# A change to a kernel

A Trainium2 kernel in raw Bass. Each change is traced through the code before it is run; then its result is given, and at the end why.

## The inputs

From the reference program:

~~~python
D_MODEL = 1024
BATCH = 1
SEQ = 256
DEPTH = 2
A_HEADS = 4
A_DK = 64
A_DV = 64
B_HEADS = 8
B_GROUPS = 2
B_HPG = B_HEADS // B_GROUPS
B_DH = 64
C_HEADS = 4
C_DH = 64
MIX_WIDTH = A_HEADS * A_DV + B_HEADS * B_DH + C_HEADS * C_DH
D_FF = 4 * D_MODEL
ROPE_THETA = 500000.0
ROT_DIM = B_DH // 4
EPS = 1e-6
NEG_BIG = -1e30
POS_BIG = 1e30
TINY = 1e-30
HGRN_CHUNK = 64
CMP_BLOCK = 32
CMP_STRIDE = 16
CMP_HIDDEN = 128
SEL_BLOCK = 64
SEL_TOPK = 16
WINDOW = 512
NSA_QBLOCK = 64
FOX_QBLOCK = 128
IN_SPLIT = (
    A_HEADS * A_DK, A_HEADS * A_DK, A_HEADS * A_DV, A_HEADS * A_DV,
    B_HEADS * B_DH,
    B_GROUPS * B_DH, B_GROUPS * B_DH,
    B_GROUPS * B_DH, B_GROUPS * B_DH,
    B_GROUPS * B_DH, B_GROUPS * B_DH,
    3 * B_HEADS,
    C_HEADS * C_DH, C_HEADS * C_DH, C_HEADS * C_DH, C_HEADS,
)
IN_WIDTH = sum(IN_SPLIT)
CTX_LEN = 256
GRID_W = 64
HALF = 0.5
D_FF_2 = 2816
N_ADA = 9
CONV_CH = 384
CONV_K = 31
N_HEADS = 8
Q_LORA = 384
KV_LORA = 256
QK_NOPE = 64
def setup_inputs(seed=0):
    out = dict(first_inputs(seed))
    for name, value in second_inputs(seed + 1).items():
        if name != "x":
            out[name + "_2"] = value
    return out
def setup_inputs(seed=0):
    import zlib
    import numpy as np
    out = dict(_drawn_inputs(seed))
    spreads = {}
    factors = {'norm1_g': 2.701,
     'hgrn_lb_logits': 4.128,
     'hgrn_onorm_g': 7.458,
     'nsa_qn_g': 8.0,
     'nsa_kn_g': 8.0,
     'nsa_cmp_pos': 8.0,
     'fox_qn_g': 8.0,
     'fox_kn_g': 8.0,
     'fox_fb': 54.104,
     'ctx_2': 8.0,
     'c_ctx_2': 3.484,
     'b_ada_2': 5.036,
     'g_ffn1_2': 8.0,
     'g_mix_2': 8.0,
     'b_dw_2': 63.257,
     'ln_g_conv_2': 64.0,
     'ln_b_conv_2': 64.0,
     'b_pw_conv_2': 50.68,
     'g_qnorm_2': 8.0,
     'w_uq_2': 4.855,
     'g_kvnorm_2': 8.0,
     'b_fourier_2': 57.067,
     'b_bgate_2': 41.358,
     'g_ffn2_2': 8.0,
     'g_final_2': 7.745}
    for name, (base, spread) in spreads.items():
        noise = np.random.default_rng([zlib.crc32(name.encode()), seed]).standard_normal(out[name].shape)
        drawn = base * np.exp(spread * noise) if base else spread * noise
        out[name] = jnp.asarray(drawn.astype(out[name].dtype))
    for name, factor in factors.items():
        out[name] = (out[name] * factor).astype(out[name].dtype)
    return out
~~~

## The kernel

This version passes the check below. Parts that the changes do not touch are left out, as marked.

~~~python
from contextlib import ExitStack
import numpy as np
import concourse.bass as bass
from concourse import mybir
F32 = mybir.dt.float32
U32 = mybir.dt.uint32
F32R = mybir.dt.float32r
ALU = mybir.AluOpType
ACT = mybir.ActivationFunctionType
AX_X = mybir.AxisListType.X
P = 128
D = 1024
KT = D // P
T = 256
TT = T // P
DEPTH = 2
# ... lines 17 to 26 left out
FF2 = 22
# ... lines 28 to 37 left out
class Product:
    def __init__(self, chunk, group, n, tiles, split, split0):
        self.chunk, self.group, self.n, self.tiles, self.cpg = chunk, group, n, tiles, len(tiles)
        self.split, self.split0 = split, split0
class Segment:
    def __init__(self, pattern, chunk, times, at):
        self.pattern, self.chunk, self.times, self.at = pattern, chunk, times, at
class Group:
    def __init__(self, m, at, i, per):
        self.m, self.at, self.i, self.per = m, at, i, per
class Unit:
    def __init__(self, kind, tt, h=0, g=0, hh=0, tile0=0, first=True, last=True):
        self.kind, self.tt, self.h, self.g, self.hh, self.tile0 = kind, tt, h, g, hh, tile0
        self.first, self.last, self.lo = first, last, hh * DH
SLOTS = 4
SLOT_TILES = 8
def stream_plan():
    plan, chunk, group, split0 = {}, 0, 0, 0
    order = []
    for l in range(DEPTH):
        order += [("in_t", l, 18, (8,), ()), ("in_a", l, 7, (8,), ()), ("cmp", l, 2, (8,) * 4, ()),
# ... lines 59 to 70 stand in the diff
        split0 += n * len(split)
        if name not in ("ada", "uv"):
            group += n
    return plan
PLAN = stream_plan()
def period(chunks):
    return next(n for n in range(2, 2 * SLOTS + 1, 2) if n * chunks % SLOTS == 0)
def segments():
    out, seen, pos = [], {}, 0
    for lin in PLAN.values():
        pattern = lin.tiles if len(set(lin.tiles)) > 1 else lin.tiles[:1]
        times = lin.n * lin.cpg // len(pattern)
        if out and out[-1].pattern == pattern:
            out[-1].times += times
        else:
            out.append(Segment(pattern, pos, times, dict(seen)))
        for w in pattern:
            seen[w] = seen.get(w, 0) + times
        pos += times * len(pattern)
# ... lines 90 to 98 left out
    at, out = 0, {}
# ... lines 100 to 111 left out
def shape_constants():
# ... lines 113 to 171 left out
    row, col = np.repeat(np.arange(T // 64), 64), np.tile(np.arange(64), T // 64)
    ang = np.concatenate([row[None] * inv[:, None]] * 2 + [col[None] * inv[:, None]] * 2, 0).astype(np.float32)
# ... lines 174 to 179 left out
        for name, (at, n) in at_of.items():
# ... lines 181 to 214 left out
        for name, (at, n) in at_of.items():
# ... lines 216 to 218 left out
def tiles(w):
# ... lines 220 to 228 left out
def pack_stream(a):
# ... lines 230 to 237 left out
    for l in range(DEPTH):
        w = a["w_in"][l]
        for lo, hi in ((256, 512), (0, 256), (1792, 1920), (2048, 2176), (1024, 1536), (2328, 2840),
                       (1536, 1792), (768, 1024)):
            halves(tiles(w[:, lo:hi]), 8)
        halves(tiles(np.concatenate([w[:, 2304:2328], w[:, 3096:3100]], 1)), 8)
        for lo, hi in ((512, 768), (1920, 2048), (2176, 2304), (2840, 3096)):
            halves(tiles(w[:, lo:hi]), 8)
        for which in range(2):
            t = a["nsa_cmp_w1"][l, which].reshape(CMP_L, DH, P).transpose(1, 0, 2)
# ... lines 248 to 250 left out
        halves(tiles(a["w_ada_2"][l]), 8)
        halves(tiles(a["w_o"][l]), 8)
        halves(tiles(a["w_up"][l]), 8)
        halves(tiles(a["w_down"][l]), 8)
# ... lines 255 to 258 left out
    for l in range(DEPTH):
        pairs(tiles(a["w1_ffn1_2"][l]), tiles(a["w3_ffn1_2"][l]))
        halves(tiles(a["w2_ffn1_2"][l]), 8)
        w = a["w_in_2"][l]
        pairs(tiles(w[:, 0:384]), tiles(w[:, 384:768]))
        halves(tiles(w[:, 1152:1408]), 8)
        halves(tiles(place(w[:, 1408:1440], NOPE)), 8)
        halves(tiles(w[:, 768:1152]), 8)
        halves(tiles(w[:, 1440:1952]), 8)
        uq = a["w_uq_2"][l].reshape(384, QH, QK)
        ukv = a["w_ukv_2"][l].reshape(256, QH, NOPE + 64)
        for h in range(QH):
            halves(tiles(place(uq[:, h], 0)), 3)
        for h in range(QH):
            halves(tiles(place(ukv[:, h, :NOPE], 0)), 2)
        v = ukv[:, :, NOPE:].reshape(2, P, 4, P).transpose(1, 0, 2, 3)
        put(v.reshape(P, 8, P))
        gate = tiles(a["w_bgate_2"][l])
        pw, four, om = (tiles(a[n][l]) for n in ("w_pw_conv_2", "w_fourier_2", "w_o_mla_2"))
# ... lines 278 to 280 left out
        halves(tiles(a["w_out_2"][l]), 8)
        pairs(tiles(a["w1_ffn2_2"][l]), tiles(a["w3_ffn2_2"][l]))
        halves(tiles(a["w2_ffn2_2"][l]), 8)
# ... lines 284 to 286 left out
class Semaphores:
    def __init__(self, sem):
# ... lines 289 to 295 left out
        self.normed = sem("normed")
# ... lines 297 to 350 left out
        self.c_ms = sem("c_ms")
        self.c_rs = sem("c_rs")
        self.c_n = sem("c_n")
        self.q_rot = sem("q_rot")
        self.q_done = sem("q_done")
        self.kr_rot = sem("kr_rot")
        self.kr_done = sem("kr_done")
        self.v_done = sem("v_done")
        self.f_mm = sem("f_mm")
        self.f_sb = sem("f_sb")
        self.sig_g = sem("sig_g")
        self.silu = sem("silu")
        self.padded = sem("padded")
        self.final = sem("final")
        self.ada_row = sem("ada_row")
        self.ada_t = sem("ada_t")
        self.ada_out = sem("ada_out")
        self.w_hi = sem("w_hi")
        self.w_lo = sem("w_lo")
# ... lines 370 to 375 stand in the diff
        def sb(name, shape, dt=F32):
            at = free[0]
            free[0] += -(-4 * int(np.prod(shape[1:])) // 32) * 32
            assert free[0] <= nc.sbuf_usable_end, name
            return nc.alloc_sbuf_tensor_at(name, shape, dt, offset=at)
        def sem(name):
            return stack.enter_context(nc.semaphore(name))
        ring = sb("ring", [P, SLOTS, SLOT_TILES * P])
        w_hi = sb("w_hi", [P, 2, SLOT_TILES * P], F32R)
        w_lo = sb("w_lo", [P, 2, SLOT_TILES * P], F32R)
        res = sb("res", [P, KT, 2 * T])
        hn_hi = sb("hn_hi", [P, KT, 2 * T], F32R)
        hn_lo = sb("hn_lo", [P, KT, 2 * T], F32R)
        hid = sb("hid", [P, FF2 * 2 * T])
        work = sb("work", [P, 14336])
        con0 = sb("con0", [P, CONST_SETS[0][1]])
        con12 = sb("con12", [P, max(CONST_SETS[1][1], CONST_SETS[2][1])])
        par0 = sb("par0", [P, PARAM_SETS[0][1]])
        par12 = sb("par12", [P, max(PARAM_SETS[1][1], PARAM_SETS[2][1])])
# ... lines 395 to 398 left out
        hid2 = hid[:, :].rearrange("p (m t) -> p m t", t=2 * T)
        sq = work[:, 4096:8192].rearrange("p (m t) -> p m t", t=2 * T)
        bank = [stack.enter_context(nc.psum_tensor(f"bank{b}", [P, 512], F32)) for b in range(8)]
# ... lines 402 to 415 left out
        limit = sum(x.n * x.cpg for x in PLAN.values()) if 2 in blocks else PLAN["ffn1", 0].chunk
# ... lines 417 to 473 left out
        def turns(eng, lin, tail=0):
            per = period(lin.cpg)
            first = per if lin.chunk < SLOTS else 0
            end = (lin.n - tail) // per
            if end - first // per < 2:
                for m in range(lin.n):
                    yield Group(m, m, 0, per)
                return
            for m in range(first):
                yield Group(m, m, 0, per)
            with eng.Fori(first // per, end) as i:
                for j in range(per):
                    yield Group(i * per + j, j, i, per)
            for m in range(end * per, lin.n):
                yield Group(m, m, 0, per)
# ... lines 489 to 494 left out
        def split_number(lin, g, j):
            return lin.split0 + g.at * len(lin.split) + j + g.i * (g.per * len(lin.split))
        def split_high(act, lin, g, j):
            n_split = len(lin.split)
            at = Group(g.m, g.at + j // n_split, g.i, g.per)
            c = lin.split[j % n_split]
            slot, number = slot_of(lin, at, c), split_number(lin, g, j)
            even = (lin.split0 + g.at * n_split + j) % 2
            wait_weights(act, lin, at, c)
            if not (isinstance(number, int) and number < 2):
                act.wait_ge(s.lo_used, number)
            w = lin.tiles[c] * P
            act.activation(w_hi[:, even, 0:w], ring[:, slot, 0:w], ACT.Copy).then_inc(s.w_hi, 1)
        def split_low(eng, lin, g, j):
            n_split = len(lin.split)
            at = Group(g.m, g.at + j // n_split, g.i, g.per)
            c = lin.split[j % n_split]
            slot = slot_of(lin, at, c)
            even = (lin.split0 + g.at * n_split + j) % 2
            number = split_number(lin, g, j)
            eng.wait_ge(s.w_hi, number + 1)
            w = lin.tiles[c] * P
            eng.tensor_tensor(w_lo[:, even, 0:w], ring[:, slot, 0:w], w_hi[:, even, 0:w].bitcast(F32),
                              ALU.subtract).then_inc(s.w_lo, 1)
        def first_split(split, eng, lin):
            split(eng, lin, Group(0, 0, 0, period(lin.cpg)), 0)
        def splits_ahead(split, eng, lin, g, following=None):
            n_split = len(lin.split)
            for j in range(1, n_split + 1):
                if not isinstance(g.m, int) or g.m * n_split + j < lin.n * n_split:
                    split(eng, lin, g, j)
            if following is not None and isinstance(g.m, int) and g.m == lin.n - 1:
# ... lines 527 to 546 stand in the diff
        def wait_banks(pe, lin, g):
            before = (lin.group + g.at) // 2 + g.i * (g.per // 2)
            if not (isinstance(before, int) and before == 0):
                pe.wait_ge(drained[parity(lin, g)], before)
        def wait_products(eng, lin, g):
            c = lin.cpg - 1
            eng.wait_ge(used[slot_of(lin, g, c)], turn_of(lin, g, c) + 1)
        def wait_drained(eng, lin, m):
            n = lin.group + m
            eng.wait_ge(drained[n % 2], n // 2 + 1)
        def wait_all_drained(eng, lin):
            for m in range(max(lin.n - 2, 0), lin.n):
                wait_drained(eng, lin, m)
        cs = conds[:, :].rearrange("p (k c) -> p k c", c=2)
        ADA_QUADS = 72 // 4
        def modulation(l):
            return mods[:, l, :].rearrange("p (n k c) -> p n k c", n=9, k=8)
        def ada_bank(l, q):
            return bank[1 + 2 * ((ADA_QUADS * l + q) % 2)]
        def ada_pe(pe, l, step):
            lin = PLAN["ada", l]
            for m in range(2 * step, min(2 * step + 2, lin.n)):
# ... lines 569 to 572 left out
                for k in range(KT):
                    mm = pe.matmul(ada_bank(l, q)[0:2, (m % 4) * P:(m % 4 + 1) * P], cs[:, k, :],
                                   ring[:, slot_of(lin, g, 0), k * P:(k + 1) * P], start=(k == 0), stop=(k == KT - 1))
# ... lines 576 to 582 left out
        def ada_act(act, l, step):
            q = (step - 2) // 2
            if step % 2 == 0 and 0 <= q < ADA_QUADS:
# ... lines 586 to 589 left out
                act.activation(ada_row[0:2, :], ada_bank(l, q)[0:2, :], ACT.Copy).then_inc(s.ada_row, 1)
# ... lines 591 to 601 left out
        OUT_LINS = [(a, l) for l in range(DEPTH) for a in ("wo", "down")] + [
            (a, l) for l in range(DEPTH) for a in ("ffn1_out", "mix_out", "ffn2_out")]
        def norm_width(n):
            return T if n < 2 * DEPTH or n >= LAST_NORM - 1 else 2 * T
        def is_split(n):
            return 2 * DEPTH <= n < LAST_NORM - 1
        def norm_act(act, n):
            w = norm_width(n)
# ... lines 610 to 613 left out
            if is_split(n):
                l, which = divmod(n - 2 * DEPTH, 3)
                for k in range(KT):
                    act.wait_ge(s.norm_value, KT * (n - 2 * DEPTH) + k + 1)
                    for c in range(w // T):
                        t = slice(c * T, (c + 1) * T)
                        last = act.activation(hn_hi[:, k, t], sq[:, k, t], ACT.Identity,
                                              bias=modulation(l)[:, SHIFT[which], k, c:c + 1])
                    last.then_inc(s.norm_hi, 1)
        def norm_pe(pe, n):
            w = norm_width(n)
            pe.wait_ge(s.squares, KT * (n + 1))
            pe.matmul(bank[7][:, 0:w], ones_d, sumsq[:, 0:w], start=True, stop=True).then_inc(s.mean_sq, 1)
        def norm_low(dve, n, k):
            w = norm_width(n)
            dve.wait_ge(s.norm_hi, KT * (n - 2 * DEPTH) + k + 1)
            l, which = divmod(n - 2 * DEPTH, 3)
            for c in range(w // T):
                t = slice(c * T, (c + 1) * T)
# ... lines 633 to 640 stand in the diff
            for tt in range(TT):
                for g in range(2):
                    for hh in range(2):
                        tile0 = 2 * g
                        for kind in ("cmp", "slc", "win"):
                            out.append(Unit(kind, tt, g=g, hh=hh, tile0=tile0,
                                                       first=kind == "cmp", last=kind == "win"))
                for hh in range(2):
                    out.append(Unit("fox", tt, hh=hh))
            base, obase = l * len(out), l * sum(x.last for x in out)
            o = 0
            for n, x in enumerate(out):
                x.u, x.o, x.l = base + n, obase + o, l
                x.keys = N_CMP if x.kind == "cmp" else T
                o += x.last
            return out
        N_UNITS1 = DEPTH * len(units_block1(0))
        N_OUTS1 = DEPTH * sum(x.last for x in units_block1(0))
        def scores(x):
# ... lines 660 to 662 left out
        def unit_scores(pe, x):
# ... lines 664 to 667 left out
            for j in range(2):
                if x.kind == "mla":
                    pass
                dst = scores(x)[:, j * x.keys:(j + 1) * x.keys]
                if x.kind == "fox":
                    mm = pe.matmul(dst, qkn[rows, 6 + j, q0:q0 + P], qkn[rows, 8 + j, :], start=True, stop=False)
                    for st in range(TT):
                        mm = pe.matmul(dst, fa[:, st, 2 * j + x.hh, q0:q0 + P], gtk[:, st, :],
                                       start=False, stop=(st == TT - 1))
                else:
                    key = kcb[rows, x.g * N_CMP:(x.g + 1) * N_CMP] if x.kind == "cmp" else \
                        kd[rows, x.g, 0 if x.kind == "slc" else 1, :]
                    mm = pe.matmul(dst, qr[rows, x.tile0 + j, q0:q0 + P], key, start=True, stop=True)
# ... lines 681 to 693 left out
        def unit_values(pe, x):
# ... lines 695 to 698 left out
            for j in range(2):
                dst = bank[7][head_cols(x), j * P:(j + 1) * P]
                for k in range(kt):
# ... lines 702 to 707 left out
                    mm = pe.matmul(dst, v, p_t, start=(x.first and j == 0 and k == 0),
# ... lines 709 to 719 left out
        def unit_mask(dve, x):
# ... lines 721 to 725 left out
            dst = sm[:, x.u % 2, 0:n].rearrange("p (j k) -> p j k", j=2)
# ... lines 727 to 730 left out
            dve.scalar_tensor_tensor(out=dst, in0=src, scalar=1.0 if x.kind == "fox" else DH ** -0.5, in1=add,
                                     op0=ALU.mult, op1=ALU.add)
            dve.drain()
            dve.tensor_reduce(mx[:, 2 * (x.u % 2):2 * (x.u % 2) + 2], dst, AX_X, ALU.max)
# ... lines 735 to 737 left out
        def unit_norm(dve, x):
# ... lines 739 to 753 left out
            if x.kind != "fox":
                br = ("cmp", "slc", "win").index(x.kind)
# ... lines 756 to 780 left out
        def unit_copy(act, x):
# ... lines 782 to 786 left out
            act.activation(pt[0:kw, x.u % 2, 0:n], bank[6][0:kw, 0:n], ACT.Copy).then_inc(s.att_c, 1)
        def unit_out(act, x):
# ... lines 789 to 793 left out
            act.activation(mixt[head_cols(x), m0:m0 + 2, t0:t0 + P],
                           bank[7][head_cols(x), 0:2 * P].rearrange("p (j q) -> p j q", j=2),
                           ACT.Copy).then_inc(s.att_o, 1)
# ... lines 797 to 813 left out
        def hg_pe(pe, l):
# ... lines 815 to 835 left out
            for kt in range(2):
                for hh in range(2):
                    rows, c0 = slice(hh * DH, hh * DH + DH), 128 + (2 * kt + hh) * DH
                    for tt in range(TT):
                        dst = bank[4][rows, kt * T + tt * P:kt * T + (tt + 1) * P]
                        pe.matmul(dst, vtok[:, tt, c0:c0 + DH], scores_hg[:, hh, kt * 2 + tt, :],
                                  start=True, stop=(tt == 0), skip_group_check=True)
                        if tt == 1:
                            mm = pe.matmul(dst, vtok[:, 0, c0:c0 + DH], scores_far[:, hh, kt, :],
# ... lines 845 to 851 left out
        def hg_dve(dve, l):
# ... lines 853 to 885 left out
            for n, L in enumerate(steps):
                ada_dve(dve, l, MIX_STEPS + n)
                dve.drain()
                if L is None:
                    take(n - 1)
                    continue
                if L == "far":
# ... lines 893 to 895 left out
                    dve.tensor_tensor(e[:, :, 0, :], end(0), v[:, :, 0, :], ALU.subtract)
                    dve.tensor_tensor(e[:, :, 1, :], end(1), v[:, :, 1, :], ALU.subtract)
# ... lines 898 to 901 left out
                else:
# ... lines 903 to 905 left out
                    dve.tensor_tensor(el, mid, gl, ALU.subtract)
                    if L == HG_CHUNK:
                        dve.tensor_copy(er, gr).then_inc(s.hg_g, 1)
                    else:
                        dve.tensor_tensor(er, gr, mid, ALU.subtract).then_inc(s.hg_g, 1)
# ... lines 911 to 913 left out
                if L == "far":
                    kl, ql = [t.rearrange("p (k h t) -> p k h t", k=2, h=2)[:, :, i, :] for t, i in ((kc, 0), (q8, 1))]
                    eh = ee.rearrange("p (k h t) -> p k h t", k=2, h=2)
                    dst = qk.rearrange("p (k h t) -> p k h t", k=2, h=2)
                    el, er, dl, dr = eh[:, :, 0, :], eh[:, :, 1, :], dst[:, :, 0, :], dst[:, :, 1, :]
# ... lines 919 to 925 left out
            dve.scalar_tensor_tensor(out=gg, in0=bank[4][:, :], scalar=param(f"onorm@{l}"), in1=ee,
                                     op0=ALU.mult, op1=ALU.mult)
            dve.tensor_tensor(sg, proj_b[:, 16 * T:18 * T], sga, ALU.mult)
            dve.drain()
            dve.tensor_tensor(mix_b[:, 0:2 * T], gg, sg, ALU.mult).then_inc(s.mixa, 1)
        def hg_act(act, l):
            act.wait_ge(s.hg_f, l + 1)
            act.activation(ee, ee, ACT.Ln)
            act.activation(gg, gg, ACT.Ln).then_inc(s.hg_ln, 1)
            for n in range(HG_STEPS - 1):
                ada_act(act, l, MIX_STEPS + n)
                u = l * (HG_STEPS - 1) + n
                act.wait_ge(s.hg_g, u + 1)
                act.activation(ee, ee, ACT.Exp).then_inc(s.hg_e, 1)
            act.wait_ge(s.hg_o, l + 1)
            act.activation(ee, bank[4][:, :], ACT.Square).then_inc(s.hg_osq, 1)
            act.wait_ge(s.hg_oms, l + 1)
            act.activation(qk, bank[5][:, :], ACT.Ln, bias=eps_col)
            act.drain()
# ... lines 945 to 951 stand in the diff
                if g.at == 0 and c == 0:
                    wait_normed(pe, norm, k)
                mm = pe.matmul(dst, ring[:, slot_of(lin, g, c), k * P:(k + 1) * P], sq[:, k, 0:w],
                               start=(k == 0), stop=(k == KT - 1))
            mm.then_inc(used[slot_of(lin, g, c)], 1)
        def dense_t(pe, lin, norm):
            w = norm_width(norm)
# ... lines 959 to 967 stand in the diff
                                   x(row), start=(row == 0), stop=(row == last))
                    row += 1
                mm.then_inc(used[slot_of(lin, g, c)], 1)
        def block1_pe(pe, l):
            norm_pe(pe, 2 * l)
            dense_t(pe, PLAN["in_t", l], 2 * l)
            lin = PLAN["in_a", l]
            for g in turns(pe, lin):
                wait_banks(pe, lin, g)
                wait_weights(pe, lin, g, 0)
                for tt in range(TT):
                    q = slice(tt * P, (tt + 1) * P)
                    for k in range(KT):
                        mm = pe.matmul(bank[2 * parity(lin, g)][:, q], sq[:, k, q],
                                       ring[:, slot_of(lin, g, 0), k * P:(k + 1) * P],
                                       start=(k == 0), stop=(k == KT - 1))
                mm.then_inc(used[slot_of(lin, g, 0)], 1)
            pe.wait_ge(s.hn_sq, l + 1)
# ... lines 986 to 1000 left out
            for g in turns(pe, lin):
                wait_banks(pe, lin, g)
                pe.wait_ge(s.blocks, 2 * l + g.m + 1)
                for c in range(4):
                    wait_weights(pe, lin, g, c)
                    for i in range(8):
                        mm = pe.matmul(bank[2 * parity(lin, g)][:, 0:2 * N_CMP],
# ... lines 1008 to 1031 left out
            for g in turns(pe, lin):
                wait_banks(pe, lin, g)
                wait_weights(pe, lin, g, 0)
                for k in range(KT):
                    mm = pe.matmul(bank[2 * parity(lin, g)][:, 0:T], ring[:, slot_of(lin, g, 0), k * P:(k + 1) * P],
                                   mixt[:, k, :], start=(k == 0), stop=(k == KT - 1))
# ... lines 1038 to 1042 left out
            for g in turns(pe, lin):
                wait_banks(pe, lin, g)
                hidden_product(pe, lin, g, lambda k: hid1[:, k, :], T)
        def block1_act(act, l):
            norm_act(act, 2 * l)
            lin = PLAN["in_t", l]
            for g in turns(act, lin, tail=2):
                wait_products(act, lin, g)
                act.activation(proj[:, g.m, :], bank[2 * parity(lin, g)][:, 0:T],
                               ACT.Copy).then_inc(drained[parity(lin, g)], 1)
            lin = PLAN["in_a", l]
            for g in turns(act, lin, tail=2):
                wait_products(act, lin, g)
                act.activation(vtok[:, :, g.m * P:(g.m + 1) * P],
                               bank[2 * parity(lin, g)][:, 0:T].rearrange("p (t c) -> p t c", t=TT),
                               ACT.Copy).then_inc(drained[parity(lin, g)], 1)
# ... lines 1059 to 1075 left out
            for g, dst in zip(turns(act, lin), (hk, hv)):
                wait_products(act, lin, g)
                act.activation(dst, bank[2 * parity(lin, g)][:, 0:2 * N_CMP],
                               ACT.Gelu_apprx_tanh).then_inc(drained[parity(lin, g)], 1)
# ... lines 1080 to 1089 left out
            for g in turns(act, lin, tail=2):
                wait_products(act, lin, g)
                q = parity(lin, g)
# ... lines 1093 to 1095 left out
            if l == DEPTH - 1 and 2 in blocks:
                first_split(split_high, act, PLAN["ffn1", 0])
        def norm1_dve(dve, n, gain):
            dve.wait_ge(s.rstd, n + 1)
            for k in range(KT):
                dve.scalar_tensor_tensor(out=sq[:, k, 0:T], in0=res[:, k, 0:T], scalar=gain[:, k:k + 1],
                                         in1=rstd[:, 0:T], op0=ALU.mult, op1=ALU.mult).then_inc(s.normed, 1)
        def square(dve, k, c0, c1):
            dve.tensor_tensor(sq[:, 0, c0:c1], res[:, k, c0:c1], res[:, k, c0:c1], ALU.mult)
            dve.drain()
            return dve.tensor_tensor(sumsq[:, c0:c1], sumsq[:, c0:c1], sq[:, 0, c0:c1], ALU.add)
        def add_to_residual(dve, lin, following, context=False):
            dve.drain()
            dve.memset(sumsq, 0.0)
            dve.drain()
            if context:
                for k in range(KT):
                    square(dve, k, T, 2 * T)
                    dve.drain()
            for g in turns(dve, lin, tail=2):
                split_following(dve, lin, g, following)
                wait_products(dve, lin, g)
                dve.tensor_tensor(res[:, g.m, 0:T], bank[2 * parity(lin, g)][:, 0:T], res[:, g.m, 0:T],
                                  ALU.add).then_inc(drained[parity(lin, g)], 1)
# ... lines 1120 to 1126 stand in the diff
            wait_drained(dve, PLAN["in_a", l], 0)
            for tt in range(TT):
                dve.tensor_tensor(lx[:, 4 * tt:4 * tt + 4], vtok[:, tt, 24:28], param(f"fb@{l}"), ALU.add)
            dve.drain()
            dve.tensor_scalar(lz, lx, 0.0, None, ALU.min)
            dve.tensor_scalar(ly, lx, -1.0, None, ALU.mult)
            dve.drain()
            dve.tensor_tensor(lx, lx, ly, ALU.max).then_inc(s.fox_in, 1)
            dve.tensor_copy(qkg, param(f"qkg@{l}"))
            dve.drain()
            dve.tensor_scalar(qkg[:, 6:8], qkg[:, 6:8], DH ** -0.5, None, ALU.mult)
            dve.drain()
            dve.wait_ge(s.hn_rs, l + 1)
            for j in range(10):
                last = dve.scalar_tensor_tensor(out=qkn[:, j, :], in0=proj[:, 4 + j, :], scalar=qkg[:, j:j + 1],
                                                in1=sqh[:, j, :], op0=ALU.mult, op1=ALU.mult)
            last.then_inc(s.qkn, 1)
            dve.drain()
            cos2 = cos.unsqueeze(1).broadcast_to([P, 2, T])
# ... lines 1146 to 1163 left out
            dve.tensor_tensor(lf, lz, ly, ALU.subtract)
# ... lines 1165 to 1189 left out
            add_to_residual(dve, PLAN["down", l], PLAN["ffn1", 0] if last and 2 in blocks else None, context=last)
# ... lines 1191 to 1281 left out
        def latent_copy(act, x):
            act.wait_ge(s.att_t, x.u + 1)
            act.wait_ge(s.att_v, x.u - 1)
            act.activation(pt[:, x.u % 2, :], bank[6][:, :], ACT.Copy).then_inc(s.att_c, 1)
        def latent_out(act, x):
            act.wait_ge(s.att_v, x.u + 1)
            rows = slice((x.h % 2) * DH, (x.h % 2) * DH + DH) if x.heads == 1 else slice(0, P)
            act.activation(att[rows, x.h // 2, x.tt * P:(x.tt + 1) * P], bank[7][rows, 0:P],
                           ACT.Copy).then_inc(s.att_o, 1)
        def gated_norm_dve(dve, l, which):
            n = 2 * DEPTH + 3 * l + which
            w = norm_width(n)
            mod = modulation(l)
            dve.wait_ge(s.rstd, n + 1)
            if is_split(n):
                for k in range(KT):
                    for c in range(w // T):
                        t = slice(c * T, (c + 1) * T)
                        last = dve.scalar_tensor_tensor(out=sq[:, k, t], in0=res[:, k, t], scalar=gs[:, which, k, c:c + 1],
# ... lines 1301 to 1304 left out
                norm_low(dve, n, KT - 1)
                return
            for k in range(KT):
                dve.tensor_tensor(sq[:, k, 0:w], res[:, k, 0:w], rstd[:, 0:w], ALU.mult)
                dve.drain()
                for c in range(w // T):
                    last = dve.tensor_scalar(sq[:, k, c * T:(c + 1) * T], sq[:, k, c * T:(c + 1) * T],
                                             gs[:, which, k, c:c + 1], mod[:, SHIFT[which], k, c:c + 1],
                                             ALU.mult, ALU.add)
                last.then_inc(s.normed, 1)
        def gated_add(dve, l, lin, which, w, following, w_next):
# ... lines 1316 to 1319 left out
            for g in turns(dve, lin, tail=2):
                split_following(dve, lin, g, following)
                wait_products(dve, lin, g)
                for c in range(w // T):
                    t = slice(c * T, (c + 1) * T)
                    last = dve.scalar_tensor_tensor(out=res[:, g.m, t], in0=bank[2 * parity(lin, g)][:, t],
                                                    scalar=mod[:, GATE[which], g.m, c:c + 1], in1=res[:, g.m, t],
                                                    op0=ALU.mult, op1=ALU.add)
                last.then_inc(drained[parity(lin, g)], 1)
                dve.drain()
                square(dve, g.m, 0, w_next).then_inc(s.squares, 1)
        def ffn_pe(pe, l, which):
            n = 2 * DEPTH + 3 * l + which
            w = norm_width(n)
            lin = PLAN["ffn1" if which == 0 else "ffn2", l]
            norm_pe(pe, n)
            gated_pair(pe, lin, n, w)
            wait_all_drained(pe, lin)
            lin = PLAN["ffn1_out" if which == 0 else "ffn2_out", l]
            for g in turns(pe, lin):
                wait_banks(pe, lin, g)
                hidden_product(pe, lin, g, lambda k: hid2[:, k, 0:w], w)
        def gated_pair(pe, lin, n, w):
            for g in turns(pe, lin):
                wait_banks(pe, lin, g)
                for c in range(2):
                    input_product(pe, lin, g, c, bank[2 * parity(lin, g) + c][:, 0:w], n, w)
        def ffn_act(act, l, which):
            n = 2 * DEPTH + 3 * l + which
            norm_act(act, n)
            lin = PLAN["ffn1" if which == 0 else "ffn2", l]
            for g in turns(act, lin, tail=2):
                splits_ahead(split_high, act, lin, g)
# ... lines 1353 to 1360 stand in the diff
            return PLAN["ffn1", l + 1] if l < DEPTH - 1 else None
        def ffn_dve(dve, l, which):
            w = norm_width(2 * DEPTH + 3 * l + which)
            gated_norm_dve(dve, l, which)
            lin = PLAN["ffn1" if which == 0 else "ffn2", l]
            before = FF2 * (2 * l + which // 2)
            out = PLAN["ffn1_out" if which == 0 else "ffn2_out", l]
            for g in turns(dve, lin, tail=2):
                splits_ahead(split_low, dve, lin, g)
                wait_products(dve, lin, g)
                dve.wait_ge(s.silu, g.m + (before + 1))
# ... lines 1372 to 1377 stand in the diff
            first = [(1, c, tt, gp) for c in range(seqs(l)) for tt in range(TT) for gp in range(2)]
            steps = first + [(2, g, 0, 0) for g in range(G4)]
            u0 = sum(len(fourier_steps(i)) for i in range(l))
            return [(u0 + n,) + x for n, x in enumerate(steps)]
        def fourier_pe(pe, l):
            wait_all_drained(pe, PLAN["lat_in", l])
            for u, stage, a, tt, gp in fourier_steps(l):
                b = bank[4 + u % 2]
                if u >= 2:
                    pe.wait_ge(s.f_sb, u - 1)
                if stage == 1:
                    for j in range(2):
                        mm = pe.matmul(b[:, j * T:(j + 1) * T],
                                       z[:, 6 + 2 * gp + j, a * T + tt * P:a * T + (tt + 1) * P], dft_c,
                                       start=True, stop=True)
                else:
                    if a == 0:
                        pe.wait_ge(s.f_sb, u)
                    for c in range(seqs(l)):
# ... lines 1397 to 1401 left out
        def fourier_act(act, l):
            for u, stage, a, tt, gp in fourier_steps(l):
                act.wait_ge(s.f_mm, u + 1)
                b = bank[4 + u % 2]
                if stage == 1:
                    act.activation(f1[:, a, tt, 2 * gp:2 * gp + 2, :], b[:, :].rearrange("p (g c) -> p g c", g=2),
                                   ACT.Copy).then_inc(s.f_sb, 1)
                else:
                    act.activation(four[:, a, 0:seqs(l) * T], b[:, 0:seqs(l) * T], ACT.Copy).then_inc(s.f_sb, 1)
        BRANCHES = (("mrg_conv", 3, 0), ("mrg_four", 4, 16), ("mrg_mla", 4, 8))
        def branch_pe(pe, l, b, g):
# ... lines 1413 to 1417 left out
            for k in range(kt):
                if k == 0:
                    wait_weights(pe, lin, g, 0)
                mm = pe.matmul(bank[2 * parity(lin, g)][:, 0:w], ring[:, slot_of(lin, g, 0), k * P:(k + 1) * P],
                               src[:, k, 0:w], start=(k == 0), stop=(k == kt - 1))
            mm.then_inc(used[slot_of(lin, g, 0)], 1)
            input_product(pe, lin, g, 1, bank[2 * parity(lin, g) + 1][:, 0:w], 2 * DEPTH + 3 * l + 1, w)
        def after_branch(l, b):
            return PLAN[BRANCHES[b + 1][0], l] if b < 2 else None
        def branch_act(act, l, b, g):
# ... lines 1428 to 1431 left out
            splits_ahead(split_high, act, lin, g, after_branch(l, b))
            wait_products(act, lin, g)
            act.activation(tmp2[:, parity(lin, g), 0:w], bank[2 * parity(lin, g) + 1][:, 0:w], ACT.Sigmoid,
                           bias=bias[:, g.m + tile0, :]).then_inc(s.sig_g, 1)
        def branch_dve(dve, l, b, g):
            w = seqs(l) * T
            lin = PLAN[BRANCHES[b][0], l]
            q = parity(lin, g)
            splits_ahead(split_low, dve, lin, g, after_branch(l, b))
            dve.wait_ge(s.sig_g, g.m + (KT * (3 * l + b) + 1))
# ... lines 1442 to 1445 left out
            dst = mrg[:, g.m, 0:w] if b == 0 else tmp4[q][:, 0:w]
            one = dve.scalar_tensor_tensor(out=dst, in0=bank[2 * q][:, 0:w], scalar=bias, in1=tmp2[:, q, 0:w],
# ... lines 1448 to 1454 left out
        def between_units(branch, eng, l, n):
            if 0 <= n < 2 * KT:
                branch(eng, l, n // KT, Group(n % KT, n % KT, 0, period(2)))
        def block2_pe(pe, l):
# ... lines 1459 to 1466 left out
            for m in range(lin.n):
                g, wg = Group(m, m, 0, lin.n), 2 * T if m < 3 else w
                wait_banks(pe, lin, g)
                input_product(pe, lin, g, 0, bank[2 * parity(lin, g)][:, 0:wg], n + 1, wg)
# ... lines 1471 to 1486 left out
            for g in turns(pe, lin):
                wait_banks(pe, lin, g)
                wait_weights(pe, lin, g, 0)
                for k in range(3):
                    mm = pe.matmul(bank[2 * parity(lin, g)][:, 0:w], ring[:, slot_of(lin, g, 0), k * P:(k + 1) * P],
# ... lines 1492 to 1498 left out
            for g in turns(pe, lin):
                wait_banks(pe, lin, g)
                wait_weights(pe, lin, g, 0)
                for k in range(2):
                    mm = pe.matmul(bank[2 * parity(lin, g)][:, :], ring[:, slot_of(lin, g, 0), k * P:(k + 1) * P],
# ... lines 1504 to 1508 left out
            for g in turns(pe, lin):
# ... lines 1510 to 1536 left out
            for g in turns(pe, PLAN["mrg_mla", l]):
# ... lines 1538 to 1540 left out
            for g in turns(pe, lin):
                wait_banks(pe, lin, g)
                wait_weights(pe, lin, g, 0)
                for k in range(KT):
                    mm = pe.matmul(bank[2 * parity(lin, g)][:, 0:w], ring[:, slot_of(lin, g, 0), k * P:(k + 1) * P],
                                   mrg[:, k, 0:w], start=(k == 0), stop=(k == KT - 1))
                mm.then_inc(used[slot_of(lin, g, 0)], 1)
            ffn_pe(pe, l, 2)
        def block2_act(act, l):
# ... lines 1550 to 1554 left out
            for g in turns(act, lin, tail=2):
                splits_ahead(split_high, act, lin, g, PLAN["lat_in", l])
                wait_products(act, lin, g)
                act.activation(tmp2[:, parity(lin, g), 0:w], bank[2 * parity(lin, g) + 1][:, 0:w],
                               ACT.Sigmoid).then_inc(s.cv_in, 1)
            lin = PLAN["lat_in", l]
            for g in range(lin.n):
                g = Group(g, g, 0, period(1))
                splits_ahead(split_high, act, lin, g)
                wait_products(act, lin, g)
                wg = 2 * T if g.m < 3 else w
                act.activation(z[:, g.m, 0:wg], bank[2 * parity(lin, g)][:, 0:wg],
                               ACT.Copy).then_inc(drained[parity(lin, g)], 1)
# ... lines 1568 to 1581 left out
            for g in turns(act, lin):
                wait_products(act, lin, g)
                act.activation(q2[:, g.m, 0:w], bank[2 * parity(lin, g)][:, 0:w],
                               ACT.Copy).then_inc(drained[parity(lin, g)], 1)
# ... lines 1586 to 1594 left out
            for g in turns(act, lin):
                wait_products(act, lin, g)
                for tt in range(4):
                    act.activation(v2[:, tt, :], bank[4 + tt][:, :], ACT.Copy).then_inc(s.v_done, 1)
            units = units_block2(l)
            first_split(split_high, act, PLAN["mrg_conv", l])
# ... lines 1601 to 1608 left out
            for g in turns(act, PLAN["mrg_mla", l], tail=2):
                branch_act(act, l, 2, g)
            if PLAN["ffn2", l].split:
                first_split(split_high, act, PLAN["ffn2", l])
            ffn_act(act, l, 2)
        def block2_dve(dve, l):
# ... lines 1615 to 1619 left out
            for i, name in enumerate(("g1", "gm", "g2")):
                dve.scalar_tensor_tensor(out=gs[:, i, :, :], in0=mod[:, SCALE[i], :, :], scalar=1.0,
                                         in1=param(f"{name}@@{l}").unsqueeze(2).broadcast_to([P, KT, 2]),
# ... lines 1623 to 1630 left out
            for g in turns(dve, lin, tail=2):
                splits_ahead(split_low, dve, lin, g)
                wait_products(dve, lin, g)
                dve.wait_ge(s.cv_in, CT * l + g.m + 1)
                dve.tensor_tensor(cvp[:, g.m, 0:seqs(l), PAD:PAD + T], both(bank[2 * parity(lin, g)], w),
                                  both(tmp2[:, parity(lin, g), :], w), ALU.mult).then_inc(drained[parity(lin, g)], 1)
            taps = param(f"dw@@{l}").rearrange("p (m k) -> p m k", k=CONV_K)
            dve.drain()
            for k in range(CONV_K):
                for m in range(CT):
                    src = cvp[:, m, 0:seqs(l), k:k + T]
                    dst = both(cvo[:, m, :], w)
                    if k == 0:
                        last = dve.tensor_scalar(dst, src, taps[:, m, 0:1], param(f"bdw@@{l}")[:, m:m + 1],
                                                 ALU.mult, ALU.add)
                    else:
                        last = dve.scalar_tensor_tensor(out=dst, in0=src, scalar=taps[:, m, k:k + 1], in1=dst,
# ... lines 1648 to 1660 left out
            for k in range(CT):
                last = dve.tensor_tensor(cvo[:, k, 0:w], cvo[:, k, 0:w], bank[4][:, 0:w], ALU.subtract)
# ... lines 1663 to 1677 left out
            for g in turns(dve, lin):
                wait_products(dve, lin, g)
                dve.tensor_tensor(k2[:, g.m, :], bank[2 * parity(lin, g)][:, :], z[:, 2, :],
                                  ALU.add).then_inc(drained[parity(lin, g)], 1)
            for u in range(4):
                dve.wait_ge(s.q_rot, 4 * l + u + 1)
                dst = q2[:, 2 * u:2 * u + 2, 0:T]
                b = both(bank[4 + u % 2], 2 * T)
                t3 = both(tmp3[:, 0, :], 2 * T)
                dve.tensor_tensor(dst, dst, mcos.unsqueeze(1).broadcast_to([P, 2, T]), ALU.mult)
                dve.tensor_tensor(t3, b, msin.unsqueeze(1).broadcast_to([P, 2, T]), ALU.mult)
                dve.drain()
                dve.tensor_tensor(dst, dst, t3, ALU.add).then_inc(s.q_done, 1)
                dve.drain()
            units = units_block2(l)
            first_split(split_low, dve, PLAN["mrg_conv", l])
# ... lines 1694 to 1699 left out
            for g in turns(dve, PLAN["mrg_mla", l], tail=2):
                branch_dve(dve, l, 2, g)
            gated_add(dve, l, PLAN["mix_out", l], 1, w, PLAN["ffn2", l] if PLAN["ffn2", l].split else None,
                      norm_width(2 * DEPTH + 3 * l + 2))
            ffn_dve(dve, l, 2)
        def pad_pool(pool, l):
            wait_all_drained(pool, PLAN["ffn1_out", l])
# ... lines 1707 to 1711 left out
        def _(sp):
            for seg in SEGMENTS:
# ... lines 1714 to 1718 left out
                def load(k, at, i):
                    for c, w in enumerate(seg.pattern):
                        chunk = seg.chunk + at * n_pat + c
                        slot, turn = chunk % SLOTS, chunk // SLOTS + i * (per * n_pat // SLOTS)
                        if not (isinstance(turn, int) and turn == 0):
                            sp.wait_ge(used[slot], turn)
                        number = k * seg.pattern.count(w) + (seg.at.get(w, 0) + seg.pattern[:c].count(w))
                        sp.dma_start(ring[:, slot, 0:w * P], streams[w][number]).then_inc(landed[slot], 16)
# ... lines 1727 to 1739 left out
            sp.wait_ge(s.final, KT)
# ... lines 1741 to 1776 left out
        def _(dve):
# ... lines 1778 to 1785 left out
            dve.tensor_tensor(lb[:, 0:2], a, lb_u[:, 0:2], ALU.subtract)
            dve.tensor_tensor(lb[:, 2:4], b, lb_u[:, 0:2], ALU.subtract).then_inc(s.lb, 1)
# ... lines 1788 to 1795 left out
            dve.tensor_tensor(lb_t[:, 0:2], lb[:, 0:2], lb[:, 0:2], ALU.subtract)
            dve.tensor_tensor(lb_t[:, 2:4], lb[:, 0:2], lb[:, 2:4], ALU.add)
            dve.drain()
            dve.tensor_tensor(lb_t[:, 2:4], lb_t[:, 2:4], lb[:, 0:2], ALU.subtract)
# ... lines 1800 to 1802 left out
            for l in range(DEPTH):
                if l == 0:
                    dve.wait_ge(s.x_in, 16)
                    for k in range(KT):
# ... lines 1807 to 1809 left out
            if 2 in blocks:
# ... lines 1811 to 1813 left out
                for k in range(KT):
                    dve.scalar_tensor_tensor(out=sq[:, k, 0:T], in0=res[:, k, 0:T], scalar=param("gfin")[:, k:k + 1],
                                             in1=rstd[:, 0:T], op0=ALU.mult, op1=ALU.mult).then_inc(s.final, 1)
            else:
                dve.drain()
                for k in range(KT):
                    dve.tensor_copy(sq[:, k, 0:T], res[:, k, 0:T]).then_inc(s.final, 1)
        @block.gpsimd
        def _(pool):
# ... lines 1823 to 1825 left out
            if 2 in blocks:
                for l in range(DEPTH):
                    pad_pool(pool, l)
                    for g in turns(pool, PLAN["lat_in", l]):
                        split_low(pool, PLAN["lat_in", l], g, 0)
def kernel(**inputs):
# ... lines 1832 to 1846 left out
    out_cm = nc.dram_tensor("out_cm", (P, KT, T), F32, kind="ExternalOutput").ap()
# ... lines 1848 to 1850 left out
~~~

## The check

Each version is built for the chip and then run in the instruction-level simulator with its race detector on. The run must end, and the outputs must be finite and agree with the reference within bounds. A version can fail by a data race, a semaphore race, a deadlock, NaN or inf, wrong values, a read of memory that it has not written, or a refusal by the build. The simulator fills memory that was never written with NaN and refuses most reads of bytes that still belong to an earlier tile. The race detector takes semaphore waits and drains, with what follows from them, as order. Queue order serves between TensorE's matmuls and transposes, except in the row-tile case below; on another engine it does not order a compute instruction's write after an earlier compute instruction's read, whatever the distance. It also counts as data races, when nothing orders them, two engines on one PSUM bank and 32-partition quadrant, reads included; two matmuls from different row tiles of one tiling mode into one bank and quadrant; and two Pool instructions in which different Q7 cores both read or both write the same 16 partitions, the cores being counted from each operand's start partition. A wait on an engine's compute instruction covers its earlier compute instructions. Most reads of SBUF or PSUM bytes last written under another tensor's name are refused, padding included.

## Change 1, to the kernel above

~~~diff
--- before.py
+++ after.py
@@ -59,12 +59,12 @@
                   ("ada", l, 72, (8,), ()), ("wo", l, 8, (8,), ()),
                   ("up", l, FF1, (8,), ()), ("down", l, 8, (8,) * 4, ())]
     for l in range(DEPTH):
-        order += [("ffn1", l, FF2, (8, 8), (0, 1)), ("ffn1_out", l, 8, (8, 8, 6), ()),
+        order += [("ffn1", l, FF2, (8, 8), (0, 1)), ("ffn1_out", l, 8, (8, 8, 6), (1,)),
                   ("conv_in", l, CT, (8, 8), (0, 1)), ("lat_in", l, 10, (8,), (0,)),
                   ("uq", l, QH, (3,), ()), ("uk", l, QH, (2,), ()), ("uv", l, 1, (8,), ()),
                   ("mrg_conv", l, 8, (3, 8), (1,)), ("mrg_four", l, 8, (4, 8), (1,)), ("mrg_mla", l, 8, (4, 8), (1,)),
                   ("mix_out", l, 8, (8,), ()), ("ffn2", l, FF2, (8, 8), (0, 1) if l < DEPTH - 1 else ()),
-                  ("ffn2_out", l, 8, (8, 8, 6), ())]
+                  ("ffn2_out", l, 8, (8, 8, 6), (1,) if l < DEPTH - 1 else ())]
     for name, l, n, tiles, split in order:
         plan[name, l] = Product(chunk, group, n, tiles, split, split0)
         chunk += n * len(tiles)
@@ -370,6 +370,9 @@
         self.lo_used = sem("lo_used")
         self.norm_value = sem("norm_value")
         self.norm_hi = sem("norm_hi")
+        self.hid_hi = sem("hid_hi")
+        self.hid_lo = sem("hid_lo")
+        self.split_normed = sem("split_normed")
 def kernel_program(nc, streams, consts, params, x_cm, ctx_cm, out_cm, blocks=(1, 2)):
     with ExitStack() as stack:
         free = [-(-nc.sbuf_base // 32) * 32]
@@ -527,20 +530,22 @@
                 first_split(split, eng, following)
         def wait_split(pe, lin, g, c):
             pe.wait_ge(s.w_lo, split_number(lin, g, lin.split.index(c)) + 1)
-        def split_product(pe, lin, g, c, dst, norm, w):
+        def split_product(pe, lin, g, c, dst, wait_part, w, start=True, stop=True):
             wait_split(pe, lin, g, c)
             number = lin.split0 + g.at * len(lin.split) + lin.split.index(c)
             n = lin.tiles[c]
             for k in range(n):
-                if g.at == 0 and c == 0:
-                    wait_normed(pe, norm, k)
-                mm = pe.matmul(dst, w_lo[:, number % 2, k * P:(k + 1) * P], hn_hi[:, k, 0:w], start=(k == 0),
-                               stop=False)
+                if g.at == 0:
+                    wait_part(0, k)
+                mm = pe.matmul(dst, w_lo[:, number % 2, k * P:(k + 1) * P], hn_hi[:, k, 0:w],
+                               start=(start and k == 0), stop=False)
             mm.then_inc(s.lo_used, 1)
             for k in range(n):
                 high = w_hi[:, number % 2, k * P:(k + 1) * P]
                 pe.matmul(dst, high, hn_hi[:, k, 0:w], start=False, stop=False)
-                mm = pe.matmul(dst, high, hn_lo[:, k, 0:w], start=False, stop=(k == n - 1))
+                if g.at == 0:
+                    wait_part(1, k)
+                mm = pe.matmul(dst, high, hn_lo[:, k, 0:w], start=False, stop=(stop and k == n - 1))
             mm.then_inc(used[slot_of(lin, g, c)], 1)
         def parity(lin, g):
             return (lin.group + g.at) % 2
@@ -633,8 +638,9 @@
                 last = dve.scalar_tensor_tensor(out=hn_lo[:, k, t], in0=sq[:, k, t],
                                                 scalar=modulation(l)[:, SHIFT[which], k, c:c + 1],
                                                 in1=hn_hi[:, k, t].bitcast(F32), op0=ALU.add, op1=ALU.subtract)
-            last.then_inc(s.normed, 1)
+            last.then_inc(s.split_normed, 1)
         def wait_normed(pe, n, k):
+            n = n if n < 2 * DEPTH else 2 * DEPTH
             pe.wait_ge(s.normed, KT * n + k + 1)
         def units_block1(l):
             out = []
@@ -945,7 +951,10 @@
             act.activation(ee, qk, ACT.Exp, scale=-0.5).then_inc(s.hg_ors, 1)
         def input_product(pe, lin, g, c, dst, norm, w):
             if lin.split:
-                split_product(pe, lin, g, c, dst, norm, w)
+                def wait_part(part, k):
+                    if c == 0:
+                        pe.wait_ge((s.norm_hi, s.split_normed)[part], KT * (norm - 2 * DEPTH) + k + 1)
+                split_product(pe, lin, g, c, dst, wait_part, w)
                 return
             wait_weights(pe, lin, g, c)
             for k in range(KT):
@@ -959,9 +968,17 @@
             for g in turns(pe, lin):
                 wait_banks(pe, lin, g)
                 input_product(pe, lin, g, 0, bank[2 * parity(lin, g)][:, 0:w], norm, w)
+        def hid_split_number(lin):
+            return [x for x in PLAN.values() if x.split and x.tiles == lin.tiles].index(lin)
         def hidden_product(pe, lin, g, x, w):
             last, row = sum(lin.tiles) - 1, 0
             for c in range(lin.cpg):
+                if c in lin.split:
+                    split_product(pe, lin, g, c, bank[2 * parity(lin, g)][:, 0:w],
+                                  lambda part, k: pe.wait_ge((s.hid_hi, s.hid_lo)[part], KT * hid_split_number(lin) + k + 1),
+                                  w, start=False, stop=False)
+                    row += lin.tiles[c]
+                    continue
                 wait_weights(pe, lin, g, c)
                 for k in range(lin.tiles[c]):
                     mm = pe.matmul(bank[2 * parity(lin, g)][:, 0:w], ring[:, slot_of(lin, g, c), k * P:(k + 1) * P],
@@ -1120,7 +1137,9 @@
                 dve.drain()
                 square(dve, g.m, 0, T).then_inc(s.squares, 1)
         def split_following(dve, lin, g, following):
-            if following and isinstance(g.m, int) and g.m == lin.n - 1:
+            if lin.split:
+                splits_ahead(split_low, dve, lin, g, following)
+            elif following and isinstance(g.m, int) and g.m == lin.n - 1:
                 first_split(split_low, dve, following)
         def block1_dve(dve, l):
             norm1_dve(dve, 2 * l, param(f"norm1@{l}"))
@@ -1353,8 +1372,16 @@
                 act.wait_ge(used[slot_of(lin, g, 0)], turn_of(lin, g, 0) + 1)
                 act.activation(tmp2[:, parity(lin, g), 0:norm_width(n)],
                                bank[2 * parity(lin, g)][:, 0:norm_width(n)], ACT.Silu).then_inc(s.silu, 1)
-            if after_ffn(l, which):
-                first_split(split_high, act, after_ffn(l, which))
+            out = PLAN["ffn1_out" if which == 0 else "ffn2_out", l]
+            if not out.split:
+                return
+            first_split(split_high, act, out)
+            wait_drained(act, lin, lin.n - 1)
+            for k in range(KT):
+                act.activation(hn_hi[:, k, 0:norm_width(n)], hid2[:, KT + k, 0:norm_width(n)],
+                               ACT.Copy).then_inc(s.hid_hi, 1)
+            for g in turns(act, out, tail=2):
+                splits_ahead(split_high, act, out, g, after_ffn(l, which))
         def after_ffn(l, which):
             if which == 0:
                 return PLAN["conv_in", l]
@@ -1372,6 +1399,12 @@
                 q = parity(lin, g)
                 dve.tensor_tensor(hid2[:, g.m, 0:w], bank[2 * q + 1][:, 0:w], tmp2[:, q, 0:w],
                                   ALU.mult).then_inc(drained[q], 1)
+            if out.split:
+                first_split(split_low, dve, out)
+                for k in range(KT):
+                    dve.wait_ge(s.hid_hi, KT * hid_split_number(out) + k + 1)
+                    dve.tensor_tensor(hn_lo[:, k, 0:w], hid2[:, KT + k, 0:w], hn_hi[:, k, 0:w].bitcast(F32),
+                                      ALU.subtract).then_inc(s.hid_lo, 1)
             n = 2 * DEPTH + 3 * l + which
             gated_add(dve, l, out, which, w, after_ffn(l, which), norm_width(n + 1))
         def fourier_steps(l):
~~~

### Trace

**Step 1, the hunks.**
- Plan: `ffn1_out` (both l) and `ffn2_out` (l=0) get split `(1,)`. Later `split0` values shift.
- Three new semaphores: `hid_hi`, `hid_lo`, `split_normed`.
- `split_product`: takes `wait_part`, `start` and `stop`; waits for part 0 before the w_lo products and part 1 before the hn_lo products.
- `norm_low` increments `split_normed`; `wait_normed` clamps n to 4.
- `input_product`: passes waits on `norm_hi` and `split_normed`.
- `hidden_product`: chunk 1 goes through `split_product` into the same bank.
- `split_following`: splits ahead within the output product.
- `ffn_act`: first split of `out`, copies of hid2 tiles 8..15 to `hn_hi`, then splits ahead.
- `ffn_dve`: first low split, then `hn_lo` from hid2 minus `hn_hi`.

**Step 2, split numbers.** `split0 += n * len(split)` gives each output product 8 numbers. High and low writers and PE all derive the buffer from `split0` plus `g.at`. PE on `ffn1_out`: `period(3)` is 4, end = 8//4 = 2, so it runs Fori 0..2. `split_number` is split0 + at + 4i, and 4 is even, so `number % 2` holds in both trips. ACT and DVE use tail=2: end = 6//4 = 1, below 2, hence unrolled with integer m. The `g.m == lin.n - 1` test therefore works at m=7.

**Step 3, normed counts.** Norms 0..3 in block 1 give 8 each, 32 in all. Norms 4..8 are split and now increment `split_normed`. The last gated norm, 9, is not split and increments `normed` to 33..40. `wait_normed(pe, 9, k)` clamps to 4 and waits 33+k. Final output uses `s.final`. LAST_NORM's definition is left out; 2·DEPTH+3·DEPTH = 10 matches `ffn2` of l=1 being unsplit and its width T.

**Step 4, is the earlier start of PE safe?** Part 0 waits `norm_hi` at 8(norm−4)+k+1, incremented by ACT after writing `hn_hi[:, k]`. ACT had waited `norm_value`, so earlier DVE work is covered too. Part 1 waits `split_normed` at the same value before touching `hn_lo[:, k]`. With c=1 in ffn1 no wait is made, but c=0 preceded it on PE. The mrg products use c=1 only; by then `conv_in` and `lat_in` have waited for all eight tiles of that norm. PSUM order still comes from `wait_banks`.

**Step 5, ACT overwriting hn_hi.** Could PE still be reading it for ffn1? ACT runs `wait_drained(act, lin, lin.n - 1)`. DVE increments that after `wait_products`, which needs `used` from the last high product of group 21. So every ffn1 read is complete. The same wait covers all of DVE's earlier hid2 writes, both parities, so tiles 8..15 are visible. `hid2[:, KT + k]` matches rows 8..15 of chunk 1. Widths agree: `norm_width(n)` on ACT and w on DVE and PE are both 2T = 512 for norms 4, 6 and 7. ACT Copy into F32R is already the form used for `w_hi`.

**Step 6, DVE writing hn_lo.** It waits `hid_hi` at 8h+k+1. `hid_split_number` lists only split products with tiles (8, 8, 6): ffn1_out 0, ffn2_out 0, ffn1_out 1, giving h = 0, 1, 2, targets 1..8, 9..16, 17..24. The hid2 tile it reads is its own earlier write with no drain shown, but `hid_hi` follows ACT's drained wait, which covers that write. PE's old hn_lo reads ended before the last `wait_products`.

**Step 7, next overwrites.** The following norm rewrites `hn_hi` and `hn_lo`. ACT waits `norm_value`, which follows `rstd`, the mean matmul, and all squares, each after `wait_products` of an output group; PE is finished with both. Pool's padding waits for `ffn1_out` drained: DVE got there only after waiting for all eight `hid_hi`, and PE after `hid_lo`. ACT's and DVE's reads of hid2 are therefore also ordered before any reuse of hid.

**Step 8, does the rotation deadlock?** Let N be `out.split0`. ACT's first split waits `lo_used >= N`, met when ffn1's last low product is done; that needs only ffn1 data. DVE's last ffn1 drain needs no split of `out`, so ACT's `wait_drained` is met. DVE then waits `w_hi >= N+1`, already issued by ACT before its copies, and then `hid_hi`. PE at group 0 waits `w_lo >= N+1`, hid_hi, hid_lo: all reachable.
Middle, m=3: ACT splits number N+4 after `lo_used >= N+4`, that is after group 3's low products; those need group 1 drained. DVE at m=3 first waits for that split, having drained 0..2. No cycle. The weight, chunk 3·4+1 = 13, replaces chunk 9 (group 3, c=0), used before group 3's c=1.
Last, m=7: the following product's first chunk, 24, replaces chunk 20 (group 6, c=2). ACT waits `lo_used >= N+8`, after group 7's low products, which need group 5 drained. All met.

**Step 9, buffer reuse of w_hi and w_lo.** Number n overwrites n−2's halves. `lo_used >= n` comes from number n−1's last low matmul. The Trainium skill's TensorE page states that MATMULs start and complete in program order, so n−2's high products are done. DVE's read of w_hi for n−2 preceded its `w_lo` increment, which PE awaited. Pool's lat_in low splits stay chained to DVE's through `w_hi` and `lo_used`, so `w_lo` increments are ordered.

**Step 10, accumulation.** c=0 starts the group at row 0; chunk 1 has start=False and stop=False throughout; `row += 8` gives 16; c=2 runs 16..21 and stops at `last` = 21. The bank is fp32 PSUM, and the skill's PSUM page makes accumulation depend on written bits, not on operand dtype. Mixing fp32 and F32R in one group is new; no printed line forbids it. The three split products lose only the low-low term. Chunk 1's missing `wait_weights` on PE is covered by ACT's wait through `w_hi` and `w_lo`, and `used` is still incremented once.

**Step 11, neighbours.** `mix_out`, `down` and the last `ffn2_out` have empty splits; `split_following` takes the old branch. The removed ACT first split of the following product reappears at m=7, and `ffn2` of l=1 had none. No SBUF is added.

**Step 12, weighing.** No fault was found. The riskiest access is ACT writing `hn_hi` over ffn1's operand, closed by `wait_drained(act, lin, lin.n - 1)`. The residual doubt is the mixed-dtype group and unseen lines. The forecast is a pass.

Verdict before the run: it passes the check (chance of passing: 88 in 100).

### Result

The version passed the check.

## Why change 1 passed

A near version failed with a data race:

~~~text
RaceCondition: Single-core race (core 0)
WRITE(hn_hi_53) without proper synchronization with prior op READ(hn_hi_53) which is PE instruction #4856, but this WRITE is only synchronized with PE instructions through #4855.
Prior Instruction I-4963 :  PE Matmult out=[dt.float32@bank3_set:[[512, 128], [1, 512]]] in=[dt.float32r@hn_hi_53_set:[[4096, 128], [1, 512]], dt.float32r@w_hi_50_set+1024:[[2048, 128], [1, 128]]] start_tensor_calc=False stop_tensor_calc=False tile_size=(128, 128) tile_position=(0, 0) 
[cut]
~~~

From that version to this one:

~~~diff
--- before.py
+++ after.py
@@ -1377,5 +1377,5 @@
                 return
             first_split(split_high, act, out)
-            wait_drained(act, lin, 2 * KT - 1)
+            wait_drained(act, lin, lin.n - 1)
             for k in range(KT):
                 act.activation(hn_hi[:, k, 0:norm_width(n)], hid2[:, KT + k, 0:norm_width(n)],
~~~

`ffn_act` copies hid2 tiles 8 to 15 into `hn_hi`, the moving operand that ffn1 (or the first ffn2) has just used. The easiest break is overwriting it while PE still multiplies with it. `wait_drained(act, lin, lin.n - 1)` waits for DVE's drain of group 21. DVE first runs `wait_products`, which waits on the `used` increment of that group's last high product, so every read is over.

The near version waited for group 2·8 − 1 = 15. Its other ACT waits reach further but still stop short: the Silu loop waits on `slot_of(lin, g, 0)`, chunk 0 only. `first_split` of `out` waits for `lo_used` up to `out.split0`, which comes from the last low product of group 21's chunk 1.

The message fits exactly. The unsynchronised read, PE #4856, writes `bank3`, a chunk 1 bank (`2 * parity(lin, g) + c`), and takes `w_hi` at +1024, the odd half, with `hn_hi` at k=0. That is the first high product after that low one; #4855 is likely the low one itself.

The deciding rule, that a write needs ordering after another engine's read, comes from the check and the message. That group 15 already covered the hid2 tiles the copies read follows from the code: tile 15 is the last.

The trace in hindsight. Step 5 decided it: it asked whether PE could still read `hn_hi` for ffn1 and closed that with group 21's drain through `wait_products`. The near version's race confirms that this was the real risk. Step 12 named the same access and line.

Recounted: norm targets 33 to 40, `hid_hi` targets 1..8, 9..16 and 17..24, `period(3)` = 4, relative chunks 13 over 9 and 24 over 20, and rows 16 to 21.



The result settles, for the simulator, step 10's doubt about fp32 and F32R products in one accumulation group. It also bears out step 3, which rested on the left-out `LAST_NORM`, so far as the check sees. The same accumulation on a chip is not run.

To carry over. When an operand buffer is reused for a second product, check that the overwriting engine's wait covers the last matmul that reads the overwritten part, here one of the last group and of its last chunk. A wait on an earlier group, on chunk 0, or on the low products alone leaves the final high products unordered.
